# A change to a kernel

A Trainium2 kernel in Tile. Each change is traced through the code before it is run; then its result is given, and at the end why.

## The inputs

From the reference program:

~~~python
D_MODEL = 1024
BATCH = 1
SEQ = 2048
DEPTH = 1
HEAD_DIM = 64
N_HEADS = D_MODEL // HEAD_DIM
N_SB_HEADS = N_HEADS // 2
N_CA_HEADS = N_HEADS - N_SB_HEADS
D_SB = N_SB_HEADS * HEAD_DIM
D_CA = N_CA_HEADS * HEAD_DIM
D_IN = 3 * D_SB + 3 * D_CA
D_FF = 4 * D_MODEL
CHUNK = 64
LEFT_CHUNKS = 8
BAND = (LEFT_CHUNKS + 1) * CHUNK
REL_CLIP = 128
N_REL = 2 * REL_CLIP + 1
Q_BLOCK = 128
EPS = 1e-6
NEG_INF = -1e30
kernel_name = "hybrid_stickbreak_chunkrel_adaln_encoder"
_drawn_inputs = setup_inputs
def setup_inputs(seed: int = 0) -> dict:
    key = jax.random.key(seed)
    ks = jax.random.split(key, 16)
    f32 = jnp.float32
    x = jax.random.normal(ks[0], (BATCH, SEQ, D_MODEL), f32)
    c = jax.random.normal(ks[1], (BATCH, D_MODEL), f32)
    g_norm1 = 1.0 + 0.01 * jax.random.normal(ks[2], (DEPTH, D_MODEL), f32)
    w_in = jax.random.normal(ks[3], (DEPTH, D_MODEL, D_IN), f32) * D_MODEL ** -0.5
    g_q = 1.0 + 0.01 * jax.random.normal(ks[4], (DEPTH, HEAD_DIM), f32)
    g_k = 1.0 + 0.01 * jax.random.normal(ks[5], (DEPTH, HEAD_DIM), f32)
    rel_bias = 0.1 * jax.random.normal(ks[6], (DEPTH, N_CA_HEADS, N_REL), f32)
    w_o = jax.random.normal(ks[7], (DEPTH, D_MODEL, D_MODEL), f32) * D_MODEL ** -0.5
    g_norm2 = 1.0 + 0.01 * jax.random.normal(ks[8], (DEPTH, D_MODEL), f32)
    w1 = jax.random.normal(ks[9], (DEPTH, D_MODEL, D_FF), f32) * D_MODEL ** -0.5
    w2 = jax.random.normal(ks[10], (DEPTH, D_FF, D_MODEL), f32) * D_FF ** -0.5
    w_ada = jax.random.normal(ks[11], (DEPTH, D_MODEL, 6 * D_MODEL), f32) * (0.5 * D_MODEL ** -0.5)
    b_ada = 0.01 * jax.random.normal(ks[12], (DEPTH, 6 * D_MODEL), f32)
    return {"x": x, "c": c, "g_norm1": g_norm1, "w_in": w_in, "g_q": g_q, "g_k": g_k,
            "rel_bias": rel_bias, "w_o": w_o, "g_norm2": g_norm2, "w1": w1, "w2": w2,
            "w_ada": w_ada, "b_ada": b_ada}
def setup_inputs(seed=0):
    import zlib
    import numpy as np
    out = dict(_drawn_inputs(seed))
    spreads = {}
    factors = {'g_norm1': 8.0, 'g_q': 8.0, 'g_k': 8.0, 'rel_bias': 8.0, 'g_norm2': 8.0, 'b_ada': 3.443}
    for name, (base, spread) in spreads.items():
        noise = np.random.default_rng([zlib.crc32(name.encode()), seed]).standard_normal(out[name].shape)
        drawn = base * np.exp(spread * noise) if base else spread * noise
        out[name] = __import__('jax').numpy.asarray(drawn.astype(out[name].dtype))
    for name, factor in factors.items():
        out[name] = (out[name] * factor).astype(out[name].dtype)
    return out
~~~

## The kernel

This version passes the check below. Parts that the changes do not touch are left out, as marked.

~~~python
from contextlib import ExitStack
from itertools import product
import concourse.bass as bass
import concourse.tile as tile
from concourse import mybir
from concourse.masks import make_identity
from concourse._compat import with_exitstack
F32 = mybir.dt.float32
F32R = mybir.dt.float32r
BF16 = mybir.dt.bfloat16
AF = mybir.ActivationFunctionType
ALU = mybir.AluOpType
AX = mybir.AxisListType
PSUM = bass.MemoryType.PSUM
DRAM = bass.MemoryType.DRAM
P = 128
S = 2048
D = 1024
HD = 64
NH = 8
DFF = 4096
KT = D // P
TB = 512
NTB = S // TB
CW = 256
NEG = -1e30
EPS = 1e-6
class Ordered:
    def __init__(self, tc, eng):
        self.tc, self.eng = tc, eng
    def __getattr__(self, name):
        f = getattr(self.eng, name)
        return lambda *x, **y: self.tc.keep_in_program_order(f(*x, **y))
class Later:
    def __init__(self):
        self.jobs = []
    def add(self, ticks, job):
        self.jobs.append([ticks, job])
    def tick(self):
        for j in self.jobs:
            j[0] -= 1
        now = [j for j in self.jobs if j[0] <= 0]
        self.jobs = [j for j in self.jobs if j[0] > 0]
        for j in now:
            j[1]()
    def flush(self):
        while self.jobs:
            self.jobs.pop(0)[1]()
@with_exitstack
def encoder_kernel(ctx, tc, xT, c, g1, g2, w_in, gqk, bias, w_o, w1, w2, w_ada, b_ada, out):
    nc = tc.nc
    act, dve, pool, sp = nc.scalar, nc.vector, nc.gpsimd, nc.sync
    pe = Ordered(tc, nc.tensor)
    osp = Ordered(tc, nc.sync)
    WIN = 640
    cpool = ctx.enter_context(tc.tile_pool(name="cpool", bufs=1))
    dram = ctx.enter_context(tc.tile_pool(name="dram", bufs=1, space=DRAM))
    hx = ctx.enter_context(ExitStack())
    hxp = hx.enter_context(tc.tile_pool(name="hxp", bufs=1))
    def scratch(name, shape, *counts):
        return {i: dram.tile(shape, F32, name=name + "_".join(map(str, i))) for i in product(*map(range, counts))}
    scr_q = scratch("scr_q", [P, 2, TB], 2, NTB, NH // 2)
    scr_k = scratch("scr_k", [2, P, TB], 2, NTB, NH // 2)
    scr_v = scratch("scr_v", [TB, NH // 2, 2 * HD], 2, NTB, 2)
    scr_m = scratch("scr_m", [P, TB], NTB, KT)
    scr_x = scratch("scr_x", [P, TB], NTB, KT)
    scr_w = scratch("scr_w", [P, KT, 2, CW], 12)
    scr_wo = scratch("scr_wo", [P, 2, KT, P], KT)
    scr_b = scratch("scr_b", [P, WIN], NH)
    scr_h = dram.tile([P, KT, 2, TB], F32, name="scr_h")
    ident = cpool.tile([P, P], F32, name="ident")
    make_identity(nc, ident)
    identb = cpool.tile([P, P], BF16, name="identb")
    dve.tensor_copy(identb, ident)
    maskb = cpool.tile([P, P], BF16, name="maskb")
    pool.memset(maskb, 0.0)
    pool.affine_select(
        out=maskb, in_=maskb, pattern=[[1, P]], base=0, channel_multiplier=-1,
        compare_op=ALU.is_gt, fill=NEG,
    )
    ones = cpool.tile([P, P], F32, name="ones")
    pool.memset(ones, 1.0)
    zero = cpool.tile([P, 1], F32, name="zero")
    pool.memset(zero, 0.0)
    mhalf = cpool.tile([P, 2 * NH], F32, name="mhalf")
    pool.memset(mhalf, -0.5)
    gcol = cpool.tile([P, 2, KT], F32, name="gcol")
    gqk_sb = cpool.tile([P, 2], F32, name="gqk_sb")
    gqk_s = cpool.tile([P, 2], F32, name="gqk_s")
    bcol = cpool.tile([P, 6 * KT], F32, name="bcol")
    mod = cpool.tile([P, 6 * KT], F32, name="mod")
    aff = cpool.tile([P, 2, KT], F32, name="aff")
    later = Later()
    def split(hi, lo, src, lo_eng=None):
        act.copy(hi, src)
        (lo_eng or dve).tensor_tensor(lo, src, hi.bitcast(F32), op=ALU.subtract)
    def rsqrt(y, v, t):
        n = v.shape[-1]
        pool.tensor_tensor(y, v, mhalf[:, :n], op=ALU.pow)
        dve.tensor_tensor(t, y, y, op=ALU.mult)
        dve.tensor_tensor(t, t, v, op=ALU.mult)
        dve.tensor_scalar(t, t, -0.5, 1.5, op0=ALU.mult, op1=ALU.add)
        dve.tensor_tensor(y, y, t, op=ALU.mult)
    def norm_sums(pl, src, tg, eng=None):
        acc = pl.tile([P, TB], F32, tag="nsa", name=f"nsa{tg}")
        for k in range(KT):
            x = src(k)
            if k == 0:
                act.activation(acc, x, AF.Square)
                continue
            sq = pl.tile([P, TB], F32, tag="nsq", name=f"nsq{tg}_{k}")
            act.activation(sq, x, AF.Square)
            (eng or dve).tensor_tensor(acc, acc, sq, op=ALU.add)
        return acc
    def norm_rstd(pl, pp, acc, tg):
        pv = pp.tile([P, TB], F32, tag="ps", name=f"pv{tg}")
        for i in range(4):
            pe.matmul(pv[:, i : i + 1], acc[:, i * P : (i + 1) * P], ones[:, 0:1], start=True, stop=True)
        v = pl.tile([P, 4], F32, tag="nv", name=f"nv{tg}")
        dve.tensor_scalar(v, pv[:, 0:4], 1.0 / D, EPS, op0=ALU.mult, op1=ALU.add)
        y = pl.tile([P, 4], F32, tag="ny", name=f"ny{tg}")
        t = pl.tile([P, 4], F32, tag="nt", name=f"nt{tg}")
        rsqrt(y, v, t)
        dg = pl.tile([P, 4, P], F32, tag="ndg", name=f"ndg{tg}", bufs=1)
        for i in range(4):
            dve.tensor_scalar_mul(dg[:, i, :], ident, y[:, i : i + 1])
        return dg
    def norm_spread(pl, pp, dg, tg):
        pr = pp.tile([P, TB], F32, tag="ps", name=f"pr{tg}")
        for i in range(4):
            pe.matmul(pr[:, i * P : (i + 1) * P], ones, dg[:, i, :], start=True, stop=True)
        r = pl.tile([P, TB], F32, tag="nsa", name=f"nr{tg}")
        dve.tensor_copy(r, pr)
        return r
    def norm_apply(which, x, k, dst, pl, tg):
        j = 3 * which * KT + k
        a, b = aff[:, which, k : k + 1], mod[:, j : j + 1]
        hi, lo = dst[:, k, 0, :], dst[:, k, 1, :]
        act.activation(hi, x, AF.Identity, scale=a, bias=b)
        y = pl.tile([P, TB], F32, tag="nsq", name=f"nap{tg}_{k}")
        dve.tensor_scalar(y, x, a, b, op0=ALU.mult, op1=ALU.add)
        dve.tensor_tensor(lo, y, hi.bitcast(F32), op=ALU.subtract)
    def mm3(ps, st_hi, st_lo, mv_hi, mv_lo, first, last):
        pe.matmul(ps, st_hi, mv_hi, start=first, stop=False)
        pe.matmul(ps, st_hi, mv_lo, start=False, stop=False)
        pe.matmul(ps, st_lo, mv_hi, start=False, stop=last)
    def store_qk(kind, ca, ps, pl, pair, tb, nm, g=None):
        st = pl.tile([P, 2, TB], F32R, tag="st", name=f"st{nm}")
        if g is None:
            split(st[:, 0, :], st[:, 1, :], ps)
        else:
            act.activation(st[:, 0, :], ps, AF.Copy, scale=g)
            dve.scalar_tensor_tensor(st[:, 1, :], ps, g, st[:, 0, :].bitcast(F32), op0=ALU.mult, op1=ALU.subtract)
        at = (ca, tb, pair)
        sp.dma_start(scr_k[at].rearrange("l d t -> d l t") if kind else scr_q[at], st.bitcast(F32))
    def store_v(ca, ps, pl, hf, tb, t2, nm):
        sv = pl.tile([P, 2, 4, 2, HD], F32R, tag="st", name=f"sv{nm}")
        split(sv[:, :, :, 0, :], sv[:, :, :, 1, :], ps.rearrange("p (t h d) -> p t h d", t=2, d=HD))
        sp.dma_start(
            scr_v[ca, tb, hf][t2 * 2 * P : (t2 + 1) * 2 * P].rearrange("(t p) h e -> p t (h e)", p=P),
            sv.rearrange("p t h l d -> p t (h l d)").bitcast(F32),
        )
    def residual(g, n, ps, xr):
        dve.scalar_tensor_tensor(xr, ps, mod[:, 2 * KT + n : 2 * KT + n + 1], xr, op0=ALU.mult, op1=ALU.add)
        sp.dma_start(scr_x[g, n], xr)
    def load_residual(g, n, pl):
        xr = pl.tile([P, TB], F32, tag="xr", name=f"xr{g}_{n}")
        sp.dma_start(xr, xT[n * P : (n + 1) * P, g * TB : (g + 1) * TB])
        return xr
    SBQK, CAQK, VALS = (2, 3, 0, 1), (6, 7, 8, 9), (4, 5, 10, 11)
    with ExitStack() as ph:
        adap = ph.enter_context(tc.tile_pool(name="adap", bufs=1))
        adaw = ph.enter_context(tc.tile_pool(name="adaw", bufs=4))
        xp = ph.enter_context(tc.tile_pool(name="xp", bufs=KT + 2))
        hp = ph.enter_context(tc.tile_pool(name="hp", bufs=1))
        np_ = ph.enter_context(tc.tile_pool(name="np_", bufs=2))
        wp = ph.enter_context(tc.tile_pool(name="wp", bufs=2))
        stp = ph.enter_context(tc.tile_pool(name="stp", bufs=4))
        pp = ph.enter_context(tc.tile_pool(name="ppA", bufs=8, space=PSUM))
        cb = adap.tile([P, D], F32, name="cb")
        cs = adap.tile([P, D], F32, name="cs")
        def ada_column(j, wa):
            m = mod[:, j : j + 1]
            dve.tensor_tensor_reduce(cb, wa, cs, 1.0, bcol[:, j : j + 1], ALU.mult, ALU.add, m)
        behind = Later()
        def ada(j, q=sp):
            wa = adaw.tile([P, D], F32, tag="wa", name=f"wa{j}")
            q.dma_start(wa, w_ada[j * P : (j + 1) * P, :])
            behind.add(2, lambda: ada_column(j, wa))
        def affine(which):
            sc = mod[:, (3 * which + 1) * KT : (3 * which + 2) * KT]
            dve.scalar_tensor_tensor(aff[:, which, :], sc, 1.0, gcol[:, which, :], op0=ALU.add, op1=ALU.mult)
        def load_raw(half, piece, q=sp):
            wr = wp.tile([P, KT, CW], F32, tag="wr", name=f"wr{half}_{piece}")
            q.dma_start(wr, w_in[piece])
            return wr
        def load_w(half, piece, q=sp, wr=None):
            if wr is None:
                wr = load_raw(half, piece, q)
            wh = wp.tile([P, KT, CW], F32R, tag="wh", name=f"wh{half}_{piece}")
            wl = wp.tile([P, KT, CW], F32R, tag="wl", name=f"wl{half}_{piece}")
            for k in (slice(0, KT // 2), slice(KT // 2, KT)):
                split(wh[:, k], wl[:, k], wr[:, k], pool)
            if q is sp:
                keep_w(half, piece, wh, wl)
            return wh, wl
        def keep_w(half, piece, wh, wl):
            if half == 0 and piece not in CAQK:
                for l, w in enumerate((wh, wl)):
                    sp.dma_start(scr_w[piece,][:, :, l, :], w.bitcast(F32))
        def project(piece, tb, ht, wh, wl):
# ... lines 212 to 214 left out
            if not ca and kind < 2:
                for n in range(2):
                    ps = pp.tile([P, TB], F32, tag="ps", name=f"pq{nm}_{n}")
                    cl = slice(n * P, (n + 1) * P)
                    for k in range(KT):
                        mm3(ps, wh[:, k, cl], wl[:, k, cl], ht[:, k, 0, :], ht[:, k, 1, :], k == 0, k == KT - 1)
                    store_qk(kind, 0, ps, stp, hf * 2 + n, tb, f"{nm}_{n}")
                    yield
                return
            if kind < 2:
                qh = stp.tile([P, 4, CW], F32, tag="qh", name=f"qh{nm}", bufs=2)
            for t2 in range(2):
                ps = pp.tile([P, TB], F32, tag="ps", name=f"pt{nm}_{t2}")
                for tt in range(2):
                    tl = slice((2 * t2 + tt) * P, (2 * t2 + tt + 1) * P)
                    for k in range(KT):
                        mm3(
                            ps[:, tt * CW : (tt + 1) * CW], ht[:, k, 0, tl], ht[:, k, 1, tl],
                            wh[:, k, :], wl[:, k, :], k == 0, k == KT - 1,
                        )
                if kind == 2:
# ... lines 236 to 238 left out
                sq = np_.tile([P, TB], F32, tag="nsq", name=f"csq{nm}_{t2}")
                act.activation(sq, ps, AF.Square)
                v = np_.tile([P, NH], F32, tag="cv", name=f"cv{nm}_{t2}")
                dve.tensor_reduce(v, sq.rearrange("p (h d) -> p h d", d=HD), axis=AX.X, op=ALU.add)
                dve.tensor_scalar(v, v, 1.0 / HD, EPS, op0=ALU.mult, op1=ALU.add)
                y = np_.tile([P, NH], F32, tag="cy", name=f"cy{nm}_{t2}")
                t = np_.tile([P, NH], F32, tag="ct", name=f"ct{nm}_{t2}")
# ... lines 246 to 252 left out
                if t2 == 1:
                    def turn(n):
                        pt = pp.tile([P, TB], F32, tag="ps", name=f"px{nm}_{n}")
                        for i in range(4):
                            pe.transpose(pt[:, i * P : (i + 1) * P], qh[:, i, n * P : (n + 1) * P], ident)
                        store_qk(
                            kind, 1, pt, stp, hf * 2 + n, tb, f"{nm}_{n}", gqk_s[:, kind : kind + 1],
                        )
# ... lines 261 to 263 left out
        def prepare_wo(n):
            raw = stp.tile([P, KT, P], F32, tag="bg", name=f"wo{n}", bufs=2)
            sp.dma_start(raw, w_o[n])
            def rest():
                hi = stp.tile([P, KT, P], F32R, tag="st", name=f"woh{n}")
                lo = stp.tile([P, KT, P], F32R, tag="st", name=f"wol{n}")
                split(hi, lo, raw)
                for l, w in enumerate((hi, lo)):
                    sp.dma_start(scr_wo[n,][:, l, :, :], w.bitcast(F32))
            behind.add(2, rest)
        def prepare_bias(h):
            b = stp.tile([P, WIN], F32, tag="bg", name=f"b{h}", bufs=2)
            sp.dma_start(b, bias[h])
            def rest():
                pool.memset(b[0:HD, WIN - HD :], NEG)
                pool.memset(b[HD:P, 0:HD], NEG)
                sp.dma_start(scr_b[h,], b)
            behind.add(2, rest)
        xts, hts, ws = {}, {}, {}
        def load_x(tb, q=sp):
            xts[tb] = []
            for k in range(KT):
                xt = xp.tile([P, TB], F32, tag="xt", name=f"xt{tb}_{k}")
                q.dma_start(xt, xT[k * P : (k + 1) * P, tb * TB : (tb + 1) * TB])
                xts[tb].append(xt)
        rts = {}
        def start_norm(tb, wait=3):
            tg = f"a{tb}"
            acc = norm_sums(np_, lambda k: xts[tb][k], tg)
            def second():
                dg = norm_rstd(np_, pp, acc, tg)
                def third():
                    rts[tb] = norm_spread(np_, pp, dg, tg)
                    def scale(ks):
                        for k in ks:
                            pool.tensor_tensor(xts[tb][k], xts[tb][k], rts[tb], op=ALU.mult)
                    if tb == 2:
                        scale(range(KT))
                    else:
                        for i in range(4):
                            behind.add(i, lambda ks=(2 * i, 2 * i + 1): scale(ks))
                later.add(3 if wait > 3 else min(2, wait), third)
            later.add(wait, second)
        def end_norm(tb, ht):
            hts[tb] = ht
            for k in range(KT):
                norm_apply(0, xts[tb][k], k, ht, np_, f"a{tb}")
        def h_tile(tb):
            if tb % 2:
                return hxp.tile([P, KT, 2, TB], F32R, tag="hx", name=f"ht{tb}")
            return hp.tile([P, KT, 2, TB], F32R, tag="hp", name=f"ht{tb}")
        act, dve, pool = (Ordered(tc, e) for e in (act, dve, pool))
        act.activation(cs[:, 0:1], zero, AF.Sigmoid)
        load_x(3, osp)
# ... lines 318 to 322 left out
        def load_first(k):
            if k % 2 == 0:
                wraw.append(wp.tile([P, 2, 3, CW], F32, tag="wr", name=f"wf{k}"))
            osp.dma_start(wraw[-1][:, k % 2], w_in[0:3, :, k, :].rearrange("g p c -> p g c"))
            for j in (KT + k, k):
                adas[j] = adaw.tile([P, D], F32, tag="wa", name=f"wa{j}")
                osp.dma_start(adas[j], w_ada[j * P : (j + 1) * P, :])
        for k in range(2):
            load_first(k)
        acc = norm_sums(np_, lambda k: xts[3][k], "a3")
        act.activation(cs, cb, AF.Sigmoid)
        dve.tensor_tensor(cs, cs, cb, op=ALU.mult)
        dg = norm_rstd(np_, pp, acc, "a3")
        r3 = norm_spread(np_, pp, dg, "a3")
        hts[3] = h_tile(3)
        wide = hp.tile([P, KT, 2, 2, CW], F32R, tag="hp", name="wide")
        wh2 = wp.tile([P, KT, CW], F32R, tag="wh", name="wh0_2")
        wl2 = wp.tile([P, KT, CW], F32R, tag="wl", name="wl0_2")
        ws[2] = (wh2, wl2)
        pss = [pp.tile([P, TB], F32, tag="ps", name=f"pq{p}_3_{n}") for p in first for n in range(2)]
        def first_w(k):
            wr = wraw[k // 2][:, k % 2]
            split(wide[:, k, 0, :, :], wide[:, k, 1, :, :], wr[:, 0:2, :], pool)
            split(wh2[:, k, :], wl2[:, k, :], wr[:, 2, :], pool)
        def first_x(k):
            x = xts[3][k]
            (dve if k < 2 else pool).tensor_tensor(x, x, r3, op=ALU.mult)
        first_w(0)
        first_w(1)
        for k in range(4):
            first_x(k)
        for k in range(KT):
# ... lines 355 to 360 left out
            )
            norm_apply(0, xts[3][k], k, hts[3], np_, "a3")
            if k + 2 < KT:
                first_w(k + 2)
            if k + 4 < KT:
                first_x(k + 4)
            for m, p in enumerate(first):
                hi, lo = (wh2[:, k], wl2[:, k]) if p == 2 else (wide[:, k, 0, p], wide[:, k, 1, p])
                for n in range(2):
# ... lines 370 to 373 left out
                    )
        act, dve, pool = nc.scalar, nc.vector, nc.gpsimd
        osp.dma_start(gcol[:, 1, :], g2)
        osp.dma_start(gqk_sb, gqk)
# ... lines 378 to 380 left out
        load_x(2, osp)
        for m, p in enumerate(first):
            for n in range(2):
                grp, hf = divmod(p, 2)
# ... lines 385 to 401 left out
        start_norm(2, 1)
        for n, (f, p, t) in enumerate(jobs):
            at = keys.index((f, p))
            for key in keys[at : at + 3]:
# ... lines 406 to 413 left out
                end_norm(2, h_tile(2))
                load_x(1)
            if (f, p, t) == (0, 4, 3):
                start_norm(1, 5)
            if (f, p, t) == (0, 10, 2):
                later.flush()
                behind.flush()
                end_norm(1, h_tile(1))
                load_x(0)
                start_norm(0, 5)
            if (f, p, t) == (1, 6, 1):
                later.flush()
                behind.flush()
                end_norm(0, h_tile(0))
                sp.dma_start(scr_h, hts[0].bitcast(F32))
            for _ in project(p, t, hts[t], *wts[f, p]):
                behind.tick()
                later.tick()
                credit += 3.0 * (f or p in CAQK)
                while todo and credit > 0:
                    cost, job = todo.pop(0)
                    job()
                    credit -= cost
        for _, job in todo:
            job()
        behind.flush()
        affine(1)
        later.flush()
    with ExitStack() as ph:
        kp = ph.enter_context(tc.tile_pool(name="kp", bufs=3))
        zp = ph.enter_context(tc.tile_pool(name="zp", bufs=2))
        op = ph.enter_context(tc.tile_pool(name="op", bufs=2))
        fp = ph.enter_context(tc.tile_pool(name="fp", bufs=3))
        ppz = ph.enter_context(tc.tile_pool(name="ppz", bufs=4, space=PSUM))
        ppo = ph.enter_context(tc.tile_pool(name="ppo", bufs=2, space=PSUM))
        ppd = ph.enter_context(tc.tile_pool(name="ppd", bufs=2, space=PSUM))
        ldq = pool
        def load_q(ca, h, g):
            q = kp.tile([P, 2, TB], F32R, tag="q", name=f"q{ca}_{h}_{g}", bufs=3)
            r = (h % 2) * HD
            for dup in range(2):
                ldq.dma_start(q[dup * HD : (dup + 1) * HD, :, :].bitcast(F32), scr_q[ca, g, h // 2][r : r + HD])
            return q
        def load_k(ca, h, tb, n, nm):
            k = kp.tile([P, n * TB], F32R, tag=f"k{ca}", name=f"k{ca}_{h}_{nm}", bufs=3)
            r = (h % 2) * HD
            for i in range(n):
                for l in range(2):
                    ldq.dma_start(
                        k[l * HD : (l + 1) * HD, i * TB : (i + 1) * TB].bitcast(F32),
                        scr_k[ca, tb + i, h // 2][l, r : r + HD],
                    )
            return k
        def load_v(ca, h, tb, n, nm):
            v = kp.tile([P, n * TB // P, 2 * HD], F32R, tag=f"v{ca}", name=f"v{ca}_{h}_{nm}", bufs=3 if ca == 0 else 2)
            for i in range(n):
                ldq.dma_start(
                    v[:, i * 4 : i * 4 + 4].bitcast(F32),
                    scr_v[ca, tb + i, h // 4][:, h % 4, :].rearrange("(b p) e -> p b e", p=P),
                )
            return v
        def finish(u):
            r = (u.h % 2) * HD
            q = HD - r
            if u.h % 2 == 0:
                pend["o"] = op.tile([P, TB], F32, tag="o", name=f"o{u.nm}")
            o = pend["o"]
            tmp = op.tile([P, TB], F32, tag="otmp", name=f"otmp{u.nm}")
            act.copy(tmp[r : r + HD, :], u.acc[q : q + HD, :])
            dve.tensor_tensor(o[r : r + HD, :], u.acc[r : r + HD, :], tmp[r : r + HD, :], op=ALU.add)
            if u.h % 2:
                sp.dma_start(scr_m[u.g, u.ca * 4 + u.h // 2], o)
        pend = {"na": 0}
        atiles = [op.tile([P, TB + 1], F32, name=f"asig{i}", bufs=1) for i in range(3)]
        class Unit:
            def __init__(self, h, g, first, last):
                self.h, self.g, self.first, self.last = h, g, first, last
                self.nm = f"{self.ca}_{h}_{g}"
                self.ws = []
                self.wt = {}
            def transposes(self, j):
                kb, q0, q1 = self.blocks[j]
                nm = f"{self.nm}_{kb}"
                wt = ppz.tile([P, TB], F32, tag="z", name=f"wt{nm}")
                for qi in range(q0, q1):
                    pe.transpose(wt[:, qi * P : (qi + 1) * P], self.weights(qi, kb), ident)
                self.wt[j] = wt
            def parts(self, j):
                kb, q0, q1 = self.blocks[j]
                nm = f"{self.nm}_{kb}"
                wt = self.wt[j]
                wh = zp.tile([P, TB], F32R, tag="wth", name=f"wth{nm}", bufs=4)
                wl = zp.tile([P, TB], F32R, tag="wtl", name=f"wtl{nm}", bufs=4)
                cols = slice(q0 * P, q1 * P)
                split(wh[:, cols], wl[:, cols], wt[:, cols])
                self.wt[j] = (wh, wl, cols, kb)
            def values(self, j):
                if j == 0 and self.first:
                    pend["acc"] = ppo.tile([P, TB], F32, tag="acc", name=f"acc{self.nm}")
                self.acc = pend["acc"]
                wh, wl, cols, kb = self.wt.pop(j)
                end = self.last and j == len(self.blocks) - 1
                pe.matmul(self.acc[:, cols], self.v[:, kb, :], wh[:, cols], start=self.first and j == 0, stop=False)
                pe.matmul(self.acc[:, cols], self.v[:, kb, :], wl[:, cols], start=False, stop=end)
                if end:
                    soon.append(lambda: finish(self))
        class SB(Unit):
            ca = 0
            def __init__(self, h, g, c):
                self.c = c
                super().__init__(h, g, c == g, c == NTB - 1)
                self.nm += f"_{c}"
                self.diag = c == g
                self.weight = 0.6 if self.diag else 1.0
                self.blocks = [(kb, 0, kb + 1 if self.diag else 4) for kb in (3, 2, 1, 0)]
            def load(self):
                if self.first:
                    pend["q"] = load_q(0, self.h, self.g)
                    pend["last"] = [None] * 4
                self.q = pend["q"]
                self.carry = pend["last"]
                self.k = load_k(0, self.h, self.c, 1, f"{self.g}_{self.c}")
            def load_values(self):
                self.v = load_v(0, self.h, self.c, 1, f"{self.g}_{self.c}")
            def scores(self, qi):
                nm = f"{self.nm}_{qi}"
                c0 = qi * P if self.diag else 0
                n = TB - c0
                self.z = z = ppz.tile([P, TB], F32, tag="z", name=f"z{nm}")
                qs = slice(qi * P, (qi + 1) * P)
                pe.matmul(z[:, :n], self.q[:, 0, qs], self.k[:, c0:], start=True, stop=False)
                pe.matmul(z[:, :n], self.q[:, 1, qs], self.k[:, c0:], start=False, stop=not self.diag)
                if self.diag:
                    pe.matmul(z[:, :P], identb, maskb, start=False, stop=True)
            def soft1(self, qi):
# ... lines 549 to 554 left out
                b = zp.tile([P, TB], F32, tag="w", name=f"b{nm}", bufs=12)
                pt = zp.tile([P, TB + 1], F32, tag="p", name=f"p{nm}", bufs=6)
# ... lines 557 to 561 left out
                )
                pool.tensor_tensor(b[:, :n], b[:, :n], pt[:, :n], op=ALU.mult)
                self.carry[qi] = pt[:, n : n + 1]
                self.ws.append((b, c0))
            def soft2(self, qi):
                pass
            def weights(self, qi, kb):
                w, c0 = self.ws[qi]
                return w[:, kb * P - c0 : (kb + 1) * P - c0]
        class CA(Unit):
            ca = 1
            def __init__(self, h, g):
                super().__init__(h, g, True, True)
                self.weight = 1.6 * (1 if g < NTB - 1 else 0.55)
                self.nk = min(2 * TB, S - g * TB)
                order = [3] + [kb for kb in (4, 2, 1, 0, 5, 6, 7) if kb < self.nk // P]
                self.blocks = [(kb, max(0, kb - 4), min(4, kb + 1)) for kb in order]
            def load(self):
                h, g, nk = self.h, self.g, self.nk
                self.q = load_q(1, h, g)
                self.k = load_k(1, h, g, nk // TB, f"{g}")
                self.bt = op.tile([P, WIN], F32, tag="bias", name=f"bias{h}_{g}", bufs=2)
                sp.dma_start(self.bt, scr_b[h,])
            def load_values(self):
                self.v = load_v(1, self.h, self.g, self.nk // TB, f"{self.g}")
            def size(self, qi):
                n = min(WIN, self.nk - qi * P)
                return n, min(n, TB)
            def scores(self, qi):
                nm = f"{self.nm}_{qi}"
                n, hn = self.size(qi)
                if qi == 0 and n > hn:
                    self.tails = ppz.tile([P, TB], F32, tag="z", name=f"ct{nm}")
                    for i in range(STEPS):
                        t = self.tails[:, i * P : (i + 1) * P]
                        ks = slice(i * P + TB, i * P + WIN)
                        for l in range(2):
                            pe.matmul(t, self.q[:, l, i * P : (i + 1) * P], self.k[:, ks], start=l == 0, stop=l == 1)
                self.z = z = ppz.tile([P, TB], F32, tag="z", name=f"cz{nm}")
                ks = slice(qi * P, qi * P + hn)
                for l in range(2):
                    pe.matmul(z[:, :hn], self.q[:, l, qi * P : (qi + 1) * P], self.k[:, ks], start=l == 0, stop=l == 1)
            def tail(self, qi):
                nm = f"{self.nm}_{qi}"
                n, hn = self.size(qi)
                s = zp.tile([P, WIN], F32, tag="p", name=f"s{nm}", bufs=6)
                m = 3e38
                if n > hn:
                    m = op.tile([P, 1], F32, tag="m0", name=f"m{nm}_0", bufs=4)
                    t = self.tails[:, qi * P : (qi + 1) * P]
                    dve.tensor_tensor_reduce(s[:, hn:n], t, self.bt[:, hn:n], -1.0, 3e38, ALU.add, ALU.min, m)
                self.sm[qi] = (s, m)
            def soft1(self, qi):
                nm = f"{self.nm}_{qi}"
                n, hn = self.size(qi)
                if qi == 0:
                    self.sm = {}
                    self.tail(0)
                self.s, m = self.sm.pop(qi)
                self.m = op.tile([P, 1], F32, tag="m1", name=f"m{nm}_1", bufs=4)
                dve.tensor_tensor_reduce(
                    self.s[:, :hn], self.z[:, :hn], self.bt[:, :hn], -1.0, m, ALU.add, ALU.min, self.m
                )
                if qi < STEPS - 1:
                    self.tail(qi + 1)
            def soft2(self, qi):
                nm = f"{self.nm}_{qi}"
                n = min(WIN, self.nk - qi * P)
                e = zp.tile([P, WIN], F32, tag="w", name=f"e{nm}", bufs=12)
                l = op.tile([P, 1], F32, tag="l", name=f"l{nm}", bufs=4)
                r = op.tile([P, 1], F32, tag="r", name=f"r{nm}", bufs=4)
                act.activation(e[:, :n], self.s[:, :n], AF.Exp, bias=self.m, scale=-1.0, accum_out=l)
                self.ws.append(e)
                def scale():
                    dve.reciprocal(r, l)
                    pool.tensor_tensor(e[:, :n], e[:, :n], r.to_broadcast([P, n]), op=ALU.mult)
                first.append(scale)
            def weights(self, qi, kb):
                return self.ws[qi][:, (kb - qi) * P : (kb - qi + 1) * P]
        RESTS = {"pause": 3, "wait": 4, "next": 1, "start": 10}
        def fill_qkv(tb, ht, pieces):
            if ht is None:
                ht = hxp.tile([P, KT, 2, TB], F32R, tag="hx", name=f"fht{tb}")
                sp.dma_start(ht.bitcast(F32), scr_h)
            def load(piece, i):
                w = fp.tile([P, KT // 2, 2, CW], F32R, tag="ow", name=f"fw{tb}_{piece}_{i}")
                sp.dma_start(w.bitcast(F32), scr_w[piece,][:, i * 4 : i * 4 + 4, :, :])
                return w
            nxt = [load(pieces[0], i) for i in range(2)]
            yield "wait" if tb == 0 else "start"
            for n, piece in enumerate(pieces):
                grp, hf = divmod(piece, 2)
                w, nxt = nxt, []
                for j in range(2):
                    nm = f"f{tb}_{piece}_{j}"
                    ps = ppd.tile([P, TB], F32, tag="ps", name=f"p{nm}")
                    last = 0 if grp < 2 else 1
                    for tt in range(last + 1):
                        tl = slice((2 * j + tt) * P, (2 * j + tt + 1) * P)
                        for k in range(KT):
                            if n + 1 < len(pieces) and j and tt == last and k in (0, 4):
                                nxt.append(load(pieces[n + 1], k // 4))
                            wk = w[k // 4][:, k % 4]
                            for i, (a, b) in enumerate(((0, 0), (0, 1), (1, 0))):
                                flags = {"start": k == 0 and i == 0, "stop": k == KT - 1 and i == 2}
                                if grp < 2:
# ... lines 668 to 672 left out
                    def keep():
                        if grp < 2:
                            store_qk(grp, 0, ps, fp, hf * 2 + j, tb, nm)
                        else:
                            store_v(grp // 3, ps, fp, hf, tb, j, nm)
                        if j:
                            have.add((piece, tb))
                    yield keep
        def outproj(g):
            mx = hxp.tile([P, KT, 2, TB], F32R, tag="hx", name=f"mx{g}")
            mo = {}
            def fetch(k):
                mo[k] = fp.tile([P, TB], F32, tag="xs", name=f"mo{g}_{k}", bufs=3)
                sp.dma_start(mo[k], scr_m[g, k])
            def load(n):
                w = fp.tile([P, 2, KT, P], F32R, tag="ow", name=f"ow{g}_{n}")
                sp.dma_start(w.bitcast(F32), scr_wo[n,])
                return w, load_residual(g, n, fp)
            def part(k):
                split(mx[:, k, 0, :], mx[:, k, 1, :], mo[k], pool)
                if k + 3 < KT:
                    fetch(k + 3)
# ... lines 695 to 702 left out
            for n in range(KT):
# ... lines 704 to 706 left out
                ps = ppd.tile([P, TB], F32, tag="ps", name=f"po{g}_{n}")
                for k in range(KT):
                    if n == 0 and k + 2 < KT:
                        part(k + 2)
                    for i, (l, m) in enumerate(((0, 0), (0, 1), (1, 0))):
                        pe.matmul(
                            ps, w[:, l, k, :], mx[:, k, m, :], start=k == 0 and i == 0, stop=k == KT - 1 and i == 2
# ... lines 714 to 716 left out
        LAG = 8
        STEPS = 4
        AVLAG = 3
        CAP = 5
# ... lines 721 to 731 left out
        def fill(part):
# ... lines 733 to 736 left out
            while credit >= 1 and filler and not rest:
                got = next(filler[0], None)
                if got is None:
                    filler.pop(0)
                elif callable(got):
                    soon.append(got)
                    rest = 1
                elif got in RESTS:
# ... lines 745 to 748 left out
        def force(f):
            got = next(f, None)
            if callable(got):
                got()
            return got is not None
        def drain():
            for f in filler:
                while force(f):
                    pass
        def load(u):
            need = (10, 11) if u.ca else (2, 3, 0, 1) + ((4, 5) if u.g == 0 else ())
            if u.g < 2:
                while not all((p, u.g) in have for p in need):
                    for job in soon:
                        job()
                    soon.clear()
                    force(filler[0])
            u.load()
        def value(u, j):
            u.values(j)
            if u.ca and u.h == NH - 1 and u.last and j == len(u.blocks) - 1 and u.g > 1:
                filler.append(outproj(u.g))
        VST = 2
        AHEAD = 2
# ... lines 773 to 775 left out
        for a in atiles:
            nc.gpsimd.memset(a[:, 0:1], 1.0)
        act, dve, pool = (Ordered(tc, e) for e in (act, dve, pool))
        steps = [(u, st) for u in units for st in range(STEPS)]
        units[0].scores(0)
        for i in range(len(steps) + LAG):
# ... lines 782 to 796 left out
                back.transposes(j)
            if front is not None:
                front.soft1(fs)
            while first:
                first.pop(0)()
            for j in js:
                back.parts(j)
                late.append((back, j))
            if front is not None:
                front.soft2(fs)
            for job in done:
                job()
            while len(late) > AVLAG:
                value(*late.pop(0))
            if i + 1 < len(steps):
                u, st = steps[i + 1]
                u.scores(st)
            fill(front.weight if front else 0.6)
        for u, j in late:
            value(u, j)
        for job in soon:
            job()
        drain()
        act, dve, pool = nc.scalar, nc.vector, nc.gpsimd
    hx.close()
    FC = 4
    with ExitStack() as ph:
        x2p = ph.enter_context(tc.tile_pool(name="x2p", bufs=2))
        mwp = ph.enter_context(tc.tile_pool(name="mwp", bufs=2))
        h2p = ph.enter_context(tc.tile_pool(name="h2p", bufs=2))
        tp = ph.enter_context(tc.tile_pool(name="tp", bufs=2))
        hdp = ph.enter_context(tc.tile_pool(name="hdp", bufs=FC + 2))
        pp = ph.enter_context(tc.tile_pool(name="ppM", bufs=8, space=PSUM))
        x2, h2 = {}, {}
        def load_x2(tb):
            x2[tb] = x2p.tile([P, KT, TB], F32, tag="x2", name=f"x2_{tb}")
            for k in range(KT):
                sp.dma_start(x2[tb][:, k, :], scr_x[tb, k])
        def start_norm2(tb, wait):
            tg = f"m{tb}"
            def load(k, i):
                x = tp.tile([P, TB], F32, tag="xs", name=f"xs{tb}_{k}_{i}", bufs=3)
                sp.dma_start(x, scr_x[tb, k])
                return x
            acc = norm_sums(tp, lambda k: load(k, 0), tg)
            def second():
                dg = norm_rstd(tp, pp, acc, tg)
                def third():
                    r = norm_spread(tp, pp, dg, tg)
                    h2[tb] = h2p.tile([P, KT, 2, TB], F32R, tag="h2", name=f"h2_{tb}")
                    for k in range(KT):
                        x = load(k, 1)
                        pool.tensor_tensor(x, x, r, op=ALU.mult)
                        norm_apply(1, x, k, h2[tb], tp, tg)
                later.add(2, third)
            later.add(wait, second)
        def wpiece(src, nm):
            n = src.shape[1]
            wr = mwp.tile([P, KT, P], F32, tag="wr", name=f"mwr{nm}")
            sp.dma_start(wr[:, :n, :], src)
            w = mwp.tile([P, 2, KT, P], F32R, tag="ow", name=f"mw{nm}")
            split(w[:, 0, :n, :], w[:, 1, :n, :], wr[:, :n, :])
            return w
        def hidden(tb, f, w, hd):
            ps = pp.tile([P, TB], F32, tag="ps", name=f"p1_{tb}_{f}")
            for k in range(KT):
                mm3(ps, w[:, 0, k, :], w[:, 1, k, :], h2[tb][:, k, 0, :], h2[tb][:, k, 1, :], k == 0, k == KT - 1)
            r = tp.tile([P, TB], F32, tag="r", name=f"r{tb}_{f}")
            act.activation(r, ps, AF.Relu)
            dve.tensor_tensor(r, r, r, op=ALU.mult)
            split(hd[:, tb % 2, 0, :], hd[:, tb % 2, 1, :], r)
        def down(tb, fc, n, w, hid):
            ps = pp.tile([P, TB], F32, tag="ps", name=f"p2_{tb}_{fc}_{n}")
            for fi in range(FC):
                h = hid[fi][:, tb % 2]
                mm3(ps, w[:, 0, fi, :], w[:, 1, fi, :], h[:, 0, :], h[:, 1, :], fi == 0, fi == FC - 1)
            acc = x2[tb][:, n, :]
            dve.scalar_tensor_tensor(acc, ps, mod[:, 5 * KT + n : 5 * KT + n + 1], acc, op0=ALU.mult, op1=ALU.add)
        mxa = [x2p.tile([P, KT // 2, 2, TB], F32R, tag="x2", name=f"mxa{i}") for i in range(2)]
        mxb = [hdp.tile([P, 2, 2, TB], F32R, tag="hd", name=f"mxb{i}") for i in range(KT // 2)]
# ... lines 877 to 881 left out
        def out_piece(t, n, k, ps):
            hi, lo = places[t](k)
            mm3(ps, ows[n][:, 0, k, :], ows[n][:, 1, k, :], hi, lo, k == 0, k == KT - 1)
        for n in range(2):
            ows[n] = mwp.tile([P, 2, KT, P], F32R, tag="ow", name=f"mwo{n}")
        mo = h2p.tile([P, 2, KT, TB], F32, tag="h2", name="mo")
# ... lines 888 to 893 left out
        def split_mixed(t, k, eng):
            hi, lo = places[t](k)
            act.copy(hi, mo[:, t, k, :])
            eng.tensor_tensor(lo, mo[:, t, k, :], hi.bitcast(F32), op=ALU.subtract)
        for k in range(KT):
            split_mixed(1, k, dve if k % 2 else pool)
        pss = [pp.tile([P, TB], F32, tag="ps", name=f"po1_{n}") for n in range(2)]
        for k in range(KT):
# ... lines 902 to 912 left out
        for i, (t, n) in enumerate(order):
            xr = load_residual(t, n, tp)
            ps = pp.tile([P, TB], F32, tag="ps", name=f"po{t}_{n}")
# ... lines 916 to 918 left out
            if t == 0 and ahead:
                m = ahead.pop(0)
                ows[m] = wpiece(w_o[m], f"o{m}")
            if i < 2:
                for k in range(4 * i, 4 * i + 4):
                    split_mixed(0, k, pool)
            if i == 0:
                start_norm2(3, 5)
# ... lines 927 to 929 left out
        NFC = DFF // P // FC
        pieces = []
        for mb in (1, 0):
            for fc in range(NFC):
                pieces += [(w1[fc * FC + i], f"1_{mb}_{fc}_{i}") for i in range(FC)]
                pieces += [(w2[n, :, fc * FC : (fc + 1) * FC, :], f"2_{mb}_{fc}_{n}") for n in range(KT)]
        ready = [wpiece(*pieces.pop(0))]
        def take():
            if pieces:
                ready.append(wpiece(*pieces.pop(0)))
            return ready.pop(0)
        for mb in (1, 0):
            ta, tb = 2 * mb + 1, 2 * mb
            for fc in range(NFC):
                fs = [fc * FC + i for i in range(FC)]
                hid = [hdp.tile([P, 2, 2, TB], F32R, tag="hd", name=f"hd{mb}_{f}") for f in fs]
                end = fc == NFC - 1
                for i in range(0, FC, 2):
                    w = [take(), take()]
                    jobs = [(j, t) for j in range(2) for t in (ta, tb)]
                    if fc == 0 and i == 0:
                        jobs = [(j, t) for t in (ta, tb) for j in range(2)]
                    for n, (j, t) in enumerate(jobs):
                        if fc == 0 and i == 0 and n == 2:
                            later.flush()
# ... lines 955 to 973 left out
def _lay_out(i):
    import numpy as np
    rel = np.clip(np.arange(640)[None, :] - np.arange(P)[:, None], -128, 128) + 128
    col = lambda v: v.reshape(-1, P).T
    return {
        "xT": i["x"][0, ::-1].T,
        "c": i["c"][0],
# ... lines 981 to 991 left out
def kernel(**inputs):
# ... lines 993 to 997 left out
    for name, a in _lay_out({k: np.asarray(v) for k, v in inputs.items()}).items():
        a = np.ascontiguousarray(a)
        arrays[f"in_{name}_dram"] = a
        args[name] = nc.dram_tensor(f"in_{name}_dram", a.shape, mybir.dt.from_np(a.dtype), kind="ExternalInput").ap()
    out = nc.dram_tensor("out_0_dram", (D, S), F32, kind="ExternalOutput").ap()
# ... lines 1003 to 1005 left out
    got = r.results[0]["out_0_dram"]
    return np.ascontiguousarray(got.T[::-1])[None]
~~~

## The check

Each version is built for the chip and then run in the instruction-level simulator with its race detector on. The run must end, and the outputs must be finite and agree with the reference within bounds. A version can fail by a data race, a semaphore race, a deadlock, NaN or inf, wrong values, a read of memory that it has not written, or a refusal by the build. The simulator fills memory that was never written with NaN and refuses most reads of bytes that still belong to an earlier tile. Tile gives a tile its slot at its first write; tiles of one tag take their slots in the order in which the code first writes them, while other ready work may be reordered; a deadlock over slots is found when the kernel is built. The race detector takes semaphore waits and drains, with what follows from them, as order. Queue order serves between TensorE's matmuls and transposes, except in the row-tile case below; on another engine it does not order a compute instruction's write after an earlier compute instruction's read, whatever the distance. It also counts as data races, when nothing orders them, two engines on one PSUM bank and 32-partition quadrant, reads included; two matmuls from different row tiles of one tiling mode into one bank and quadrant; and two Pool instructions in which different Q7 cores both read or both write the same 16 partitions, the cores being counted from each operand's start partition. A wait on an engine's compute instruction covers its earlier compute instructions. Most reads of SBUF or PSUM bytes last written under another tensor's name are refused, padding included.

## Change 1, to the kernel above

~~~diff
--- before.py
+++ after.py
@@ -90,6 +90,8 @@
     bcol = cpool.tile([P, 6 * KT], F32, name="bcol")
     mod = cpool.tile([P, 6 * KT], F32, name="mod")
     aff = cpool.tile([P, 2, KT], F32, name="aff")
+    fill_to = cpool.tile([P, 440], F32, name="fill_to")
+    pool.memset(fill_to[:, 0:1], 0.0)
     later = Later()
     def split(hi, lo, src, lo_eng=None):
         act.copy(hi, src)
@@ -173,9 +175,9 @@
         adaw = ph.enter_context(tc.tile_pool(name="adaw", bufs=4))
         xp = ph.enter_context(tc.tile_pool(name="xp", bufs=KT + 2))
         hp = ph.enter_context(tc.tile_pool(name="hp", bufs=1))
-        np_ = ph.enter_context(tc.tile_pool(name="np_", bufs=2))
         wp = ph.enter_context(tc.tile_pool(name="wp", bufs=2))
         stp = ph.enter_context(tc.tile_pool(name="stp", bufs=4))
+        np_ = ph.enter_context(tc.tile_pool(name="np_", bufs=2))
         pp = ph.enter_context(tc.tile_pool(name="ppA", bufs=8, space=PSUM))
         cb = adap.tile([P, D], F32, name="cb")
         cs = adap.tile([P, D], F32, name="cs")
@@ -441,9 +443,10 @@
         later.flush()
     with ExitStack() as ph:
         kp = ph.enter_context(tc.tile_pool(name="kp", bufs=3))
+        fp = ph.enter_context(tc.tile_pool(name="fp", bufs=3))
+        wtp = ph.enter_context(tc.tile_pool(name="wtp", bufs=4))
         zp = ph.enter_context(tc.tile_pool(name="zp", bufs=2))
         op = ph.enter_context(tc.tile_pool(name="op", bufs=2))
-        fp = ph.enter_context(tc.tile_pool(name="fp", bufs=3))
         ppz = ph.enter_context(tc.tile_pool(name="ppz", bufs=4, space=PSUM))
         ppo = ph.enter_context(tc.tile_pool(name="ppo", bufs=2, space=PSUM))
         ppd = ph.enter_context(tc.tile_pool(name="ppd", bufs=2, space=PSUM))
@@ -502,8 +505,8 @@
                 kb, q0, q1 = self.blocks[j]
                 nm = f"{self.nm}_{kb}"
                 wt = self.wt[j]
-                wh = zp.tile([P, TB], F32R, tag="wth", name=f"wth{nm}", bufs=4)
-                wl = zp.tile([P, TB], F32R, tag="wtl", name=f"wtl{nm}", bufs=4)
+                wh = wtp.tile([P, TB], F32R, tag="wth", name=f"wth{nm}")
+                wl = wtp.tile([P, TB], F32R, tag="wtl", name=f"wtl{nm}")
                 cols = slice(q0 * P, q1 * P)
                 split(wh[:, cols], wl[:, cols], wt[:, cols])
                 self.wt[j] = (wh, wl, cols, kb)
@@ -824,8 +827,8 @@
         x2p = ph.enter_context(tc.tile_pool(name="x2p", bufs=2))
         mwp = ph.enter_context(tc.tile_pool(name="mwp", bufs=2))
         h2p = ph.enter_context(tc.tile_pool(name="h2p", bufs=2))
+        hdp = ph.enter_context(tc.tile_pool(name="hdp", bufs=FC + 2))
         tp = ph.enter_context(tc.tile_pool(name="tp", bufs=2))
-        hdp = ph.enter_context(tc.tile_pool(name="hdp", bufs=FC + 2))
         pp = ph.enter_context(tc.tile_pool(name="ppM", bufs=8, space=PSUM))
         x2, h2 = {}, {}
         def load_x2(tb):
~~~

### Trace

1. Hunks in diff order.
 - `cpool` gains `fill_to`, [P, 440] F32, and a Pool memset of its column 0.
 - In the first phase `np_` opens after `wp` and `stp`, with unchanged tags.
 - In the attention phase `fp` opens right after `kp`, and a new pool `wtp` with bufs=4 opens before `zp`.
 - `parts` takes tags `wth` and `wtl` from `wtp` instead of from `zp` with bufs=4.
 - In the last phase `hdp` opens before `tp`.

2. `fill_to` operands. `pool.memset(fill_to[:, 0:1], 0.0)` writes 4 bytes on each of 128 partitions of SBUF. Its Pool neighbours are the `mhalf` memset and whatever first follows. Nothing reads `fill_to`, so columns 1 to 439 staying unwritten is harmless. Its bytes are disjoint from `mhalf`, and fp32 in SBUF is legal for Pool.

3. Slots of `wth` and `wtl`. Does the move alter rotation? Before, each tag had 4 slots by an explicit argument; now the pool default is 4. Block 0 takes slot 0, block 3 slot 3, and block 4 reuses slot 0 after the two `values` matmuls of block 0. `zp` keeps `w` at 12 and `p` at 6, both explicit. The ring depth is the same for a first, a middle and the last block, so no new slot cycle arises. `split(wh[:, cols], ...)` writes exactly the `cols` that `values` reads. Names agree.

4. Pool order. `np_`, `fp` and `hdp` are created before any of their tiles. `FC = 4` stands before `hdp`. The phase pools close with their ExitStack, `hxp` remains until `hx.close()`, and Tile tracks the reuse of addresses. PSUM pools are untouched: 8 banks in the first phase, 4+2+2 in attention, 8 in the last.

5. Space, in bytes per partition with tiles padded to 32. The limit is 224 KiB less 16 KiB, 212992 bytes, as the Trainium skill's page "SBUF — State Buffer" gives it (it writes ≈208 KiB).
 - `cpool` before: ident 512, identb 256, maskb 256, ones 512, zero 32, mhalf 64, gcol 64, gqk_sb 32, gqk_s 32, bcol 192, mod 192, aff 64, together 2208.
 - `fill_to` adds 440×4 = 1760, giving 3968.
 - `hxp`: 8×2×512×4 = 32768. The base below the phases is 36736.

6. First phase: adap 8192, adaw 16384, xp 20480, hp 32768, wp 3×16384 = 49152. stp: st 16384, qh 8192, bg 8192, so 32768. np_: nsa 4096, nsq 4096, ndg 2048, six small tags at 64 = 384, so 10624. The sum is 170368; with the base 207104. That leaves 5888.

7. Attention phase.
 - kp: q 12288, k0 6144, k1 12288, v0 6144, v1 8192 = 45056.
 - fp (bufs 3): ow 24576, st 12288, xs 6144, xr 6144 = 49152.
 - wtp: 2×4×2048 = 16384.
 - zp: w 12×2560 = 30720, p 6×2560 = 15360, so 46080. The largest tile of each tag is the [P, 640] one of `CA`.
 - op: o 4096, otmp 4096, three asig tiles of 2052 padded to 2080 = 6240, bias 5120, m0, m1, l and r each 4×32 = 512. So 20064.
 - Sum: 45056+49152+16384+46080+20064 = 176736.
 With the base of 36736 this is 213472, against 212992: over by 480. Does the earlier version fit the same count? It needed 211712, leaving 1280, which agrees with its passing. The added 1760 exceeds that room.

8. Can the count be too high? Every listed tag is written in printed code; `xr` comes through `load_residual(g, n, fp)` and `st` through `store_qk(..., fp, ...)`. `soft1`, `fill_qkv` and `outproj` have left-out lines, which could only add tiles. Moving `wth` and `wtl` is neutral. Without padding, asig and the small tiles would shrink by 608 bytes in all and the sum would fit at 212864; but padding of SBUF tiles to 32 bytes is the allocator's stated rule, so the larger figure stands.

9. Last phase: x2p 32768, mwp 24576, h2p 65536, hdp 49152, tp 24768 (nsa, nsq, r and xr 4096 each, xs 6144, ndg 2048, smalls 192), sum 196800. With `cpool` at 3968 it is 200768, which fits since `hxp` is closed.

10. Weighing. The reorderings and the new pool change addresses, and ring depths, names and operands hold. The one finding is the attention phase exceeding SBUF by 480 bytes, caused by `fill_to` living in `cpool` throughout. It would be met in the build, before any simulation. The forecast is a refusal for lack of space; the remaining doubt is the small margin, which rests on padding and on the exact limit.

Verdict before the run: the build refuses it (chance of passing: 17 in 100).

### Result

The version was refused by the build.

~~~text
ValueError: Not enough space for pool "op" with 19.59375 kb per partition, max_allocated=0 in MemoryType.SB. There was 18.96875 kb per partition left
  Pool allocated at kernel.py:449
  line 1007, in kernel: encoder_kernel(tc, **args, out=out)
~~~

## Trying a fix

Step 7 found this. The message asks 19.59375 kb for "op", its 20064 bytes, against 18.96875 kb: 640 bytes short rather than 480. `fill_to`'s 1760 bytes must become at most 1120. Narrowing it keeps every pool move and ring depth; 256 columns take 1024.

~~~diff
--- before.py
+++ after.py
@@ -91,5 +91,5 @@
     mod = cpool.tile([P, 6 * KT], F32, name="mod")
     aff = cpool.tile([P, 2, KT], F32, name="aff")
-    fill_to = cpool.tile([P, 440], F32, name="fill_to")
+    fill_to = cpool.tile([P, 256], F32, name="fill_to")
     pool.memset(fill_to[:, 0:1], 0.0)
     later = Later()
~~~

The narrower tile returns 736 bytes per partition, so "op" should find 20160 bytes for its 20064, with 96 to spare. It is the last SBUF pool of its phase, and the other phases have more room by steps 6 and 9. The memset still lies inside the tile. What remains is that the refusal hid a slot deadlock or a race from the moved pools; unchanged depths and names make that unlikely. Chance of passing: 90 in 100.

The patched version passed the check.

The run confirms that `op` and everything after it now fit, and that the moved pools, untested until then, pass as they stand; the patched version was not run on a chip. The patch cures the fault and gives up 184 unread columns. "Must become at most 1120" holds only if nothing else shrinks: `fill_to` in `adap`, closed before attention, would also free the space. That place was not run.

## Why change 1 failed

The rule that decides the case comes from the message: a pool must fit whole, with its tiles padded, in what is left per partition when it is allocated. Before the change, the room left in the attention phase, the tightest of the three, protected these lines. `cpool` stays open in every phase, so a tile added to it takes from that room even though nothing in attention reads it.

On a chip. The build refuses this version, so no program exists and nothing reaches a chip.

The trace in hindsight. Step 7 decided it, and by the real cause. Its figure for the pool `op` equals the message's, but its margins are false: "over by 480" is 640, and "leaving 1280" is 1120. The 160 bytes between lie in what is allocated ahead of `op`, left-out lines included, or in the assumed limit of 212992; the message does not say which. The other totals, 207104 and 200768, recount correctly from the printed tiles. The result settles the doubt about padding for `op`: without it the pool would ask for 532 bytes less. Step 8's claim that the unpadded sum "would fit at 212864" is not borne out. That sum leaves out the same 160 bytes. With the message's 19424 bytes left, and 76 more from unpadded tiles in `cpool`, `op` would still need 19532 and find 19500, unless those 160 bytes were partly padding too. Step 8 rested partly on left-out lines of `soft1`, `fill_qkv` and `outproj`, as it said. The pass of the patched version bears out step 10, that ring depths, names and operands hold.

To carry over. When a change adds a tile to a pool that stays open through every phase, add up each phase in padded bytes and compare the growth with the room left in the tightest one, treating a hand sum within a few hundred bytes of the limit as uncertain.
